# A change to a kernel

A Trainium2 kernel in raw Bass. Each change is traced through the code before it is run; then its result is given, and at the end why.

## The inputs

From the reference program:

~~~python
D_MODEL = 1024
BATCH = 1
SEQ = 512
DEPTH = 1
CHUNK = 64
Q_BLOCK = 128
PLE_DIM = 256
D_FF = 4 * D_MODEL
EPS = 1e-6
GLA_HEADS = 4
GLA_DK = D_MODEL // 16
GLA_DV = D_MODEL // 8
GLA_GATE_RANK = 16
GLA_TAU = 16.0
GLA_WIDTH = GLA_HEADS * GLA_DV
MLA_HEADS = 8
MLA_NOPE = 64
MLA_ROPE = 32
MLA_V = 64
MLA_QK = MLA_NOPE + MLA_ROPE
MLA_Q_RANK = 256
MLA_KV_RANK = 128
MLA_WIDTH = MLA_HEADS * MLA_V
ROPE_THETA = 10000.0
D_MIX = GLA_WIDTH + MLA_WIDTH
IN_SPLITS = (GLA_HEADS * GLA_DK, GLA_HEADS * GLA_DK, GLA_WIDTH, GLA_GATE_RANK,
             GLA_WIDTH, MLA_Q_RANK, MLA_KV_RANK, MLA_ROPE)
D_IN = (GLA_HEADS * GLA_DK * 2 + GLA_WIDTH * 2 + GLA_GATE_RANK
        + MLA_Q_RANK + MLA_KV_RANK + MLA_ROPE)
DEPTH_2 = 2
N_MIXERS = 2
POOL_WINDOWS = (2, 4, 8, 16)
POOL_GROUPS = len(POOL_WINDOWS)
POOL_GW = D_MODEL // POOL_GROUPS
N_HEADS = 16
HEAD_DIM = D_MODEL // N_HEADS
LEFT_CHUNKS = 8
BAND_CHUNKS = LEFT_CHUNKS + 1
BAND = BAND_CHUNKS * CHUNK
REL_CLIP = 256
def setup_inputs(seed=0):
    out = dict(first_inputs(seed))
    for name, value in second_inputs(seed + 1).items():
        if name != "x":
            out[name + "_2"] = value
    return out
def setup_inputs(seed=0):
    import zlib
    import numpy as np
    out = dict(_drawn_inputs(seed))
    spreads = {}
    factors = {'gla_gate_b': 2.862,
     'mla_q_norm': 5.756,
     'mla_kv_norm': 3.155,
     'qk_norm_q': 5.426,
     'qk_norm_k': 5.377,
     'ple_norm': 4.417,
     'b_ple_gate': 4.48,
     'mix_norm_2': 5.76,
     'ffn_norm_2': 4.712,
     'pool_b_2': 4.63,
     'attn_q_norm_2': 8.0,
     'attn_k_norm_2': 8.0,
     'attn_rel_bias_2': 8.0,
     'ffn_conv_b_2': 6.759}
    for name, (base, spread) in spreads.items():
        noise = np.random.default_rng([zlib.crc32(name.encode()), seed]).standard_normal(out[name].shape)
        drawn = base * np.exp(spread * noise) if base else spread * noise
        out[name] = __import__('jax').numpy.asarray(drawn.astype(out[name].dtype))
    for name, factor in factors.items():
        out[name] = (out[name] * factor).astype(out[name].dtype)
    return out
~~~

## The kernel

This version passes the check below. Parts that the changes do not touch are left out, as marked.

~~~python
import math
from contextlib import ExitStack
import numpy as np
import concourse.bass as bass
from concourse import mybir
F = mybir.dt.float32
R = mybir.dt.float32r
I32 = mybir.dt.int32
ALU = mybir.AluOpType
MUL, ADD, SUB, MAX, MIN, POW = ALU.mult, ALU.add, ALU.subtract, ALU.max, ALU.min, ALU.pow
AF = mybir.ActivationFunctionType
AX = mybir.AxisListType
P = 128
S = 512
D = 1024
NT = 4
EPS = 1e-6
UE = 2048
NR, NW, NH = 2, 3, 10
GH, GK, GV = 4, 64, 128
MH, MN, MR, MV, MQ, MK = 8, 64, 32, 64, 96, 100
# ... lines 22 to 32 left out
C_ID, C_ONE, C_HALF, C_SCAN, C_IF, C_SEEN, C_ZERO = 0, 128, 256, 384, 896, 912, 914
NCC = 916
# ... lines 35 to 77 left out
MIXED = UNIT["wout", 0]
# ... lines 79 to 83 left out
    def mark(self, *name):
        self.n += 1
        if self.known:
            assert self.value[name] == self.n, name
        else:
            assert name not in self.value, name
            self.value[name] = self.n
        return self.sem, 1
# ... lines 92 to 99 left out
    def wait_ge(self, *tokens):
        for sem, n in tokens:
            if self.passed.get(id(sem), 0) < n:
                self.e.wait_ge(sem, n)
                self.passed[id(sem)] = n
# ... lines 105 to 110 left out
class Arena:
    def __init__(self, nc, at, end):
        self.nc, self.at, self.end = nc, at, end
    def tile(self, name, shape, dt=F):
        t = self.over(name, shape, self.at, dt)
        size = 4
        for n in shape[1:]:
            size *= n
        self.at += (size + 31) // 32 * 32
        assert self.at <= self.end, (name, self.at, self.end)
        return t
    def over(self, name, shape, at, dt=F):
        return self.nc.alloc_sbuf_tensor_at(name, shape, dt, offset=at)
class Kit:
    pass
def memory(nc, ctx):
    k = Kit()
    a = Arena(nc, (nc.sbuf_base + 63) // 64 * 64, nc.sbuf_usable_end)
    k.bank = [ctx.enter_context(nc.psum_tensor(f"bank{i}", [P, 512], F)) for i in range(8)]
    k.cst = a.tile("cst", [P, NCC])
# ... lines 131 to 140 left out
    wl_at = a.at
    k.WL = [a.tile(f"WL{i}", [P, UE], R) for i in range(NW)]
    k.rb = a.tile("rb", [P, S])
    k.sq = [a.tile(f"sq{i}", [P, S]) for i in range(2)]
    dg_at = a.at
    k.dg = a.tile("dg", [P, 4, P])
    k.t2s = [a.tile(f"t2s{i}", [P, S]) for i in range(2)]
# ... lines 148 to 150 left out
    k.acc = k.dg[:, :, :].rearrange("p q n -> p (q n)")
    k.ident = k.cst[:, C_ID:C_ID + P]
    k.ones = k.cst[:, C_ONE:C_ONE + P]
# ... lines 154 to 159 stand in the diff
    low_at = a.at
    k.low = a.tile("low", [64, S])
    k.el = a.tile("el", [P, 2, 8])
# ... lines 163 to 165 left out
    k.qm = a.tile("qm", [P, MH, 4, MK])
    km_at = a.at
    k.km = a.tile("km", [P, MH, 4, MK])
    k.OM = [a.over(f"OM{p}", [P, S], km_at + 4 * 8 * MK * p, R) for p in range(4)]
    k.msk = a.tile("msk", [P, 7, P], I32)
    k.vm = a.tile("vm", [P, 4, 512])
# ... lines 172 to 174 left out
    k.tmp = a.over("tmp", [P, 6 * S], cqb_at)
    k.posi = a.tile("posi", [P, 4], I32)
    k.posf = a.tile("posf", [P, 4])
    k.rq3 = a.tile("rq3", [P, 8])
# ... lines 179 to 187 stand in the diff
    k.krot = a.over("krot", [P, 4, MR], shared + 4 * 128)
    k.krs = a.over("krs", [P, 4, MR], shared + 4 * 256)
    k.krp = a.over("krp", [P, 4, 4, 16], shared + 4 * 384)
    k.ks = a.over("ks", [P, 4], shared + 4 * 640)
    k.qT = [a.over(f"qT{i}", [P, S], x_at + 4 * S * i) for i in range(4)]
    k.kT = [a.over(f"kT{i}", [P, S], x_at + 4 * S * (4 + i)) for i in range(4)]
# ... lines 194 to 200 stand in the diff
    a.at = base
    k.HH = [a.tile(f"HH{i}", [P, S], R) for i in range(NH)]
# ... lines 203 to 217 left out
    a.at = inner
    k.cvs = [a.tile(f"cvs{i}", [P, S]) for i in range(2)]
    a.at = base
# ... lines 221 to 226 left out
    k.qs = a.tile("qs_", [P, 512])
# ... lines 228 to 236 left out
    def semaphore(name):
        return ctx.enter_context(nc.semaphore(name))
    k.MM = Count(semaphore("product_done"))
    k.WHI = Count(semaphore("weights_high"))
    k.WLO = Count(semaphore("weights_low"))
    k.ACT = Count(semaphore("scalar_done"))
    k.DVE = Count(semaphore("vector_done"))
    k.POOL = Count(semaphore("pool_done"))
# ... lines 245 to 250 left out
    k.arrived = {name: semaphore(f"{name}_in") for name in ("cst", "par", "gw2", "msk", "row", "pos", "pe", "rel", "ev", "band", "gains")}
# ... lines 252 to 349 left out
ATTEND = [s for p in range(0, 8, 2) for s in (((p, 0), (p, 2)), ((p, 3),), ((p, 1), (p + 1, 1)), ((p + 1, 0), (p + 1, 2)),
                                              ((p + 1, 3),))]
def pieces(u):
    out, at = [], 0
    for p, q in ATTEND[u]:
        out.append((len(out), p, q, at, (q + 1) * P))
        at += (q + 1) * P
    return out
def valued(s):
    out = [(s - 1, x) for x in pieces(s - 1)[1:] if ATTEND[s - 1][0][0] != x[1]] if s % 5 == 3 else []
    return out + [(s, x) for x in pieces(s) if ATTEND[s][0][0] == x[1]]
def attend_order():
# ... lines 362 to 371 left out
    def group():
        nonlocal done, n
        blk, q, half = groups[done]
# ... lines 375 to 400 left out
    for _ in range(20):
        low()
        group()
    steps, last = len(ATTEND), 11
    parts, tail = [(m, i) for m in range(8) for i in range(2)], steps + 2 - last
    for s in range(steps + 3):
# ... lines 407 to 425 left out
        else:
            for m, i in parts[16 * (s - last - 1) // tail:16 * (s - last) // tail]:
# ... lines 428 to 434 left out
def fill_order():
    out = [("squares", 0, q) for q in range(NT)]
    out += [("root", 0, 0)] + [("squares", 1, q) for q in range(NT)] + [("shared", 1, 0), ("root", 1, 0), ("angles", 0, 0)]
# ... lines 438 to 446 stand in the diff
def tensor_program(k, e):
    w = Waits(e)
    bank, cst, ones, ident, AH, AL, dg, sq = k.bank, k.cst, k.ones, k.ident, k.AH, k.AL, k.dg, k.sq
    MM, ACT, DVE, POOL, WLO = k.MM, k.ACT, k.DVE, k.POOL, k.WLO
    free = [[] for _ in range(8)]
# ... lines 452 to 467 left out
    def product(u, kc, c, b, ks=range(8), ends=(0, 7)):
# ... lines 469 to 473 left out
    def norm_sums(i, added, *rest):
        w.wait_ge(added, arrived(k, "cst"), *free[7], *rest[1:])
        for q in range(NT):
            t = e.matmul(bank[7][:, q:q + 1], dg[:, q, :], ones[:, 0:1], start=True, stop=not rest, skip_group_check=True)
            if rest:
                t = e.matmul(bank[7][:, q:q + 1], rest[0][:, q * P:(q + 1) * P], ones[:, 0:1], start=False, stop=True,
                             skip_group_check=True)
        t.then_inc(*MM.mark("sums", i))
        free[7] = [DVE("m4", i)]
# ... lines 483 to 485 left out
        free[7] = [ACT("rb", i)]
# ... lines 487 to 519 left out
    for _ in range(ZEROS):
# ... lines 521 to 535 left out
    free[0], free[1], free[2], free[3] = [DVE("low")], [DVE("c", 2)], [DVE("c", 0)], [DVE("c", 1)]
# ... lines 537 to 549 left out
        free[b] = [DVE("gq", i)]
# ... lines 551 to 553 left out
    free[6] = [DVE("mq3")]
# ... lines 555 to 557 left out
    for q in range(NT):
        for n in range(2):
            b = next_bank(6)
            w.wait_ge(*free[b])
            cs = slice(384 * n, 384 * n + 384)
# ... lines 563 to 571 left out
    for q in range(NT):
        for n in range(2):
            b = next_bank(6)
            w.wait_ge(*free[b])
            cs = slice(512 * n, 512 * n + 512)
            triple_t(bank[b][:, :], k.cqH[:, 2, q * P:(q + 1) * P], k.cqL[:, 2, q * P:(q + 1) * P],
                     a[:, 0, cs], l[:, 0, cs], True, True).then_inc(*in_bank(b, "ukv", q, n))
# ... lines 579 to 584 left out
    free[6] = [ACT("krb")]
# ... lines 586 to 591 left out
        free[b] = [DVE("gx", j)]
    u = UNIT["gk", 0]
    w.wait_ge(WLO(u))
    for i in range(2):
        b = next_bank(6)
        w.wait_ge(*free[b])
        product(u, 8, i, b).then_inc(*in_bank(b, "gk", i))
        free[b] = [DVE("gk", i)]
    MM.also("unit", u)
    bs = [next_bank(6) for _ in range(NT)]
    for half in range(2):
        u = UNIT["gv", half]
        a, l = split_view(k, u, 4)
        w.wait_ge(WLO(u))
        for q in range(NT):
            rows = slice(q * P, (q + 1) * P)
            w.wait_ge(*free[bs[q]])
            for c in range(4):
                t = triple_t(bank[bs[q]][:, :], AH[:, 4 * half + c, rows], AL[:, 4 * half + c, rows], a[:, c, :], l[:, c, :],
                             half == 0 and c == 0, half == 1 and c == 3)
            t.then_inc(*in_bank(bs[q], "gv", half, q))
# ... lines 613 to 619 stand in the diff
        w.wait_ge(DVE("norm1", 3) if x else DVE("rope", 0), POOL("seen"), *free[b])
        for c in range(NT):
            t = e.transpose(bank[b][0:MK, c * P:(c + 1) * P], (k.qm, k.km)[x][:, g, c, :], ident)
        t.then_inc(*in_bank(b, "head", x, g))
        free[b] = [ACT("head", x, g)]
    def gate_part(i):
        first = sum(GATED[x] for x in GATED if x < i)
        for n in range(first, first + GATED[i]):
            h, c = divmod(n, 8)
            u = UNIT["gr", h // 2]
            a, l = split_view(k, u, 8)
            cols = slice(h % 2 * P, h % 2 * P + P)
# ... lines 632 to 634 left out
            if c == 7:
                t.then_inc(*in_bank(2, "gr", h))
# ... lines 637 to 643 stand in the diff
            r0 = 64 * (c % 2)
            if c < 2:
                w.wait_ge(*free[b])
            for hh in range(2):
                h = 2 * j + hh
                t = e.matmul(bank[b][64 * hh:64 * hh + 64, (c // 2) * P:(c // 2 + 1) * P],
                             k.kd[r0:r0 + 64, c // 2, j * P + 64 * hh:j * P + 64 * hh + 64],
                             k.gv[r0:r0 + 64, c // 2, h * GV:(h + 1) * GV], start=True, stop=True, skip_group_check=True)
            if c in (5, 6):
                t.then_inc(*MM.mark("state", j, c % 2))
# ... lines 654 to 719 stand in the diff
        cols = slice(m % 4 * P, m % 4 * P + P)
        b = (3, 2, 0, 1)[m % 4]
        w.wait_ge(WLO(u), *free[b])
        for c in range(4):
            w.wait_ge(DVE("ol", 4 + c))
            t = triple(bank[b][:, :], a[:, c, cols], l[:, c, cols], k.OM[c][:, :], k.LM[c][:, :], c == 0, c == 3)
        t.then_inc(*in_bank(b, "res", 1, m))
        free[b] = [DVE("x", 1, m)]
        MM.also("unit", u)
    def outputs(j):
        ob = (4, 5) if j == 0 else (6, 4)
        w.wait_ge(DVE("kept", 6, j, 1))
        for hh in range(2):
            h = 2 * j + hh
            w.wait_ge(*free[ob[hh]])
            for q in range(NT):
# ... lines 736 to 742 stand in the diff
                cs = slice(c * 64, c * 64 + 64)
                t = e.matmul(bank[ob[hh]][:, cs], k.ST[rows, j, c - 1, :], k.dd[rows, j, cs], start=False, stop=True,
                             skip_group_check=True)
                if c == 7:
                    t.then_inc(*MM.mark("og", 2 * j + hh))
                    free[ob[hh]] = [ACT("og", 2 * j + hh)]
    def out_sums(h):
# ... lines 750 to 752 left out
        for q in range(NT):
            t = e.matmul(bank[7][:, 4 * h + q:4 * h + q + 1], sq[h % 2][:, q * P:(q + 1) * P], ones[:, 0:1],
                         start=True, stop=True, skip_group_check=True)
        t.then_inc(*MM.mark("osum", h))
# ... lines 757 to 766 left out
    free[7] = [DVE("mg", 0)]
# ... lines 768 to 771 left out
    free[7] = [DVE("mg", 1)]
# ... lines 773 to 804 left out
        free[b] = [DVE("x", 16, x)]
# ... lines 806 to 820 left out
        free[b] = [DVE("x", n, m)]
# ... lines 822 to 824 left out
    for step, *x in mlp_order():
        if step == "open":
            w.wait_ge(WLO(UNIT["up", 0]))
            bs = [next_bank(7), next_bank(7)]
# ... lines 829 to 863 left out
        free[b] = [ACT("proj", m)]
# ... lines 865 to 875 left out
        free[b] = [DVE("pg", m)]
# ... lines 877 to 880 left out
    def mix_rows(q, b, groups):
        rows = slice(q * P, (q + 1) * P)
# ... lines 883 to 888 left out
    for half in range(2):
        bs = [next_bank(7) for _ in range(NT)]
# ... lines 891 to 909 left out
        free[b] = [DVE("x", 7, m)]
# ... lines 911 to 961 left out
    bs, wo = [0] * NT, UNIT["wo", 0]
# ... lines 963 to 974 left out
    for step, *x in attend_order():
# ... lines 976 to 1025 left out
        elif step == "values":
# ... lines 1027 to 1033 left out
            todo = valued(s)
# ... lines 1035 to 1053 left out
    bs = (3, 4, 0, 1)
# ... lines 1055 to 1058 left out
        free[bs[x]] = [DVE("x", 15, x)]
# ... lines 1060 to 1062 left out
        free[b] = [DVE("x", 15, 4 + x)]
# ... lines 1064 to 1066 left out
def scalar_program(k, e):
    w = Waits(e)
    bank, cst, par, X, AH, sq, t2s = k.bank, k.cst, k.par, k.X, k.AH, k.sq, k.t2s
    MM, ACT, DVE, POOL, WHI = k.MM, k.ACT, k.DVE, k.POOL, k.WHI
# ... lines 1071 to 1075 left out
        before = [v for v in range(u) if SLOT_OF[v] == SLOT_OF[u]]
# ... lines 1077 to 1090 left out
    def half_split(u):
        raw, h, _, _ = half_of(k, u)
        w.wait_ge(loaded(k, u))
        e.activation(h, raw, AF.Copy).then_inc(*WHI.mark(u))
    def piece_split(u, x):
        raw, h, _, _ = piece_of(k, u, x)
# ... lines 1097 to 1106 left out
        elif c in (4, 5):
# ... lines 1108 to 1124 left out
    def fill(n):
        for _ in range(n):
            step, i, q = next(fills, ("", 0, 0))
            if step == "squares":
                w.wait_ge(DVE("km", q) if i else DVE("qm", q, 1))
                if i or q > 1:
                    w.wait_ge(DVE("zsum", *divmod(4 * i + q - 2, 4)))
# ... lines 1132 to 1142 left out
    for q in range(NT):
        w.wait_ge(MM("ukv", q, 1), POOL("rq3"))
        e.activation(k.vm[:, q, :], bank[k.where["ukv", q, 1]][:, :], AF.Copy, scale=k.rq3[:, 4 + q:5 + q]).then_inc(*ACT.mark("vm", q))
# ... lines 1146 to 1148 left out
    e.activation(k.kr[:, :, :], bank[6][:, 0:128].rearrange("p (q d) -> p q d", d=MR), AF.Copy).then_inc(*ACT.mark("krb"))
    fill(7)
    split(7)
    gx, ge = (t2s[0], sq[0]), (t2s[1], sq[1])
    for j in range(2):
        w.wait_ge(DVE("gx", j), DVE("cl", 1), MM("csum", 2))
        e.activation(ge[j][:, :], gx[j][:, :], AF.Abs).then_inc(*ACT.mark("gabs", j))
    for j in range(2):
        w.wait_ge(ACT("gabs", j))
        e.activation(ge[j][:, :], ge[j][:, :], AF.Exp, scale=-1.0).then_inc(*ACT.mark("gexp", j))
    for j in range(2):
        w.wait_ge(ACT("gexp", j))
        e.activation(ge[j][:, :], ge[j][:, :], AF.Ln, bias=1.0).then_inc(*ACT.mark("gln", j))
    split(8)
    split(9)
    w.wait_ge(DVE("zsum", 1, 3))
# ... lines 1165 to 1171 stand in the diff
        x = 2 * (u % 2) + hh
# ... lines 1173 to 1184 stand in the diff
    def quarter(u, x):
        n = PLAN[u][2] // 4
        w.wait_ge(loaded(k, u), MM("unit", UNIT["gr", 0]))
        e.activation(k.WH[SLOT_OF[u]][:, x * n:x * n + n], k.RAW[RAW_OF[u]][:, x * n:x * n + n], AF.Copy).then_inc(
# ... lines 1189 to 1232 stand in the diff
    for j in range(2):
        ob = (4, 5) if j == 0 else (6, 4)
        for hh in range(2):
            w.wait_ge(MM("og", 2 * j + hh))
# ... lines 1237 to 1243 stand in the diff
    for h in range(GH):
        w.wait_ge(DVE("gained", h), MM("gr", 3))
        e.activation(AH[:, h, :], k.AT[:, h, :], AF.Copy).then_inc(*ACT.mark("oh", h))
    split(UNIT["up", 0])
    w.wait_ge(MM("ospread", 3), MM("osum", 3))
    for n, m in enumerate(TILES):
# ... lines 1250 to 1258 left out
    e.activation(k.pH[:, :, :], k.pe_x[:, :, :], AF.Copy).then_inc(*ACT.mark("pH"))
# ... lines 1260 to 1262 left out
    for step, *x in mlp_order():
# ... lines 1264 to 1267 left out
        elif step == "rest":
# ... lines 1269 to 1273 left out
            e.activation(t2s[i][:, :], k.t1s[i][:, 0:S], AF.Square).then_inc(*ACT.mark("usq", m))
            w.wait_ge(ACT("usq", m))
            free_high("down", m, 2, lambda m: m // 8)
            e.activation(k.HH[m % NH][:, :], t2s[i][:, :], AF.Copy).then_inc(*ACT.mark("hh", "down", m))
# ... lines 1278 to 1354 left out
    for step, *x in attend_order():
        if step == "high":
            split(*x)
        elif step == "v":
            blk, q = x
            w.wait_ge(MM("qkv", blk, 1, q), r4_done)
            e.activation(k.v2[:, q, (blk - 4) * 512:(blk - 3) * 512], bank[k.where["qkv", blk, 1, q]][:, :], AF.Copy,
                         scale=k.r4[:, q:q + 1]).then_inc(*ACT.mark("v2", blk, q))
# ... lines 1363 to 1401 left out
def vector_program(k, e):
    w = Waits(e)
    bank, cst, par, X, AH, AL, dg, ident = k.bank, k.cst, k.par, k.X, k.AH, k.AL, k.dg, k.ident
    rb, t2s, sq, where = k.rb, k.t2s, k.sq, k.where
    MM, ACT, DVE, POOL, WHI, WLO = k.MM, k.ACT, k.DVE, k.POOL, k.WHI, k.WLO
# ... lines 1407 to 1413 left out
    def quarter(u, x):
        n, j = PLAN[u][2] // 4, SLOT_OF[u]
        cols = slice(x * n, x * n + n)
        w.wait_ge(WHI(u) if x == 3 else WHI("quarter", u, x))
        e.tensor_tensor(k.WL[j][:, cols], k.RAW[RAW_OF[u]][:, cols], k.WH[j][:, cols].bitcast(F), SUB).then_inc(
            *(WLO.mark(u) if x == 3 else WLO.mark("quarter", u, x)))
# ... lines 1420 to 1441 left out
        raw, h, l, _ = half_of(k, u)
# ... lines 1443 to 1445 left out
        raw, h, l, _ = piece_of(k, u, x)
# ... lines 1447 to 1454 left out
        elif c in (4, 5):
# ... lines 1456 to 1478 left out
        e.scalar_tensor_tensor(k.gq[:, i, :], bank[where["gq", i]][:, :], GK ** -0.5, rb[:, :], MUL, MUL).then_inc(*DVE.mark("gq", i))
# ... lines 1480 to 1500 left out
    def angles():
        ang, nn, r0, r1, _, _, sc = (k.trig[:, i, :, :].rearrange("p q f -> p (q f)") for i in range(7))
# ... lines 1503 to 1522 left out
        e.tensor_scalar(r1, r0, math.pi / 2, None, ADD).then_inc(*DVE.mark("quarter"))
        w.wait_ge(DVE("quarter"))
        e.tensor_scalar(sc, r1, math.pi, TWO_PI, ALU.is_gt, MUL).then_inc(*DVE.mark("over"))
# ... lines 1526 to 1529 left out
    def fill(n):
        for _ in range(n):
# ... lines 1532 to 1586 left out
            elif step == "turn2":
# ... lines 1588 to 1590 left out
                e.tensor_tensor(y2, t[:, 2], t[:, 3], ADD).then_inc(*DVE.mark("rope", i))
# ... lines 1592 to 1599 left out
    gx, ge = (t2s[0], sq[0]), (t2s[1], sq[1])
    for j in range(2):
        w.wait_ge(MM("gate", j), ACT("csq", 2), DVE("cl", 2), MM("csum", 2))
        e.tensor_scalar(gx[j][:, :], bank[where["gate", j]][:, :], gain(PC_GB, j), None, ADD).then_inc(*DVE.mark("gx", j))
    fill(4)
    for i in range(2):
        w.wait_ge(MM("gk", i))
        e.scalar_tensor_tensor(k.gk[:, i, :], bank[where["gk", i]][:, :], 1.0, rb[:, :], MUL, MUL).then_inc(*DVE.mark("gk", i))
# ... lines 1608 to 1610 left out
    for j in range(2):
        w.wait_ge(ACT("gln", j))
        e.scalar_tensor_tensor(gx[j][:, :], gx[j][:, :], 0.0, ge[j][:, :], MIN, SUB).then_inc(*DVE.mark("gate", j))
    fill(4)
# ... lines 1615 to 1627 stand in the diff
                w.wait_ge((k.arrived["msk"], 16), WLO(UNIT["gr", 1]))
                e.tensor_tensor(o, bank[b][:, :].rearrange("p (q n) -> p q n", q=4), m, MUL).then_inc(*DVE.mark("kept", lv, j, hh))
                continue
# ... lines 1631 to 1666 stand in the diff
            if c == 0:
# ... lines 1668 to 1734 stand in the diff
        w.wait_ge((k.x_in[m], 32))
        add_to_x(1, m, bank[where["res", 1, m]][:, :], MM("res", 1, m))
    def mean_out(i):
        w.wait_ge(MM("osum", 2 * i + 1))
        e.tensor_scalar(k.mg[:, 8 * i:8 * i + 8], bank[7][:, 8 * i:8 * i + 8], 1.0 / GV, EPS, MUL, ADD).then_inc(*DVE.mark("mg", i))
# ... lines 1740 to 1743 left out
    def out_diagonal(h):
        w.wait_ge(POOL("rg", h // 2))
# ... lines 1746 to 1749 left out
        e.tensor_tensor(d, ident[:, None, :].to_broadcast([P, 4, P]), r[:, :, None].to_broadcast([P, 4, P]), MUL).then_inc(
# ... lines 1751 to 1755 left out
    def low_out(h):
        w.wait_ge(ACT("oh", h))
        e.tensor_tensor(AL[:, h, :], k.AT[:, h, :], AH[:, h, :].bitcast(F), SUB).then_inc(*DVE.mark("ol", h))
# ... lines 1759 to 1937 left out
    for step, *x in attend_order():
# ... lines 1939 to 1959 left out
        elif step == "largest":
            i, = x
            for hh in range(2):
# ... lines 1963 to 1966 left out
                for j, p, _, at, n in pieces(i):
                    h = 2 * p + hh
                    w.wait_ge((k.gb_in[h % 4], 32 * (h // 4 + 1)))
                    t = e.tensor_tensor_reduce(out=k.pb2[y][:, at:at + n], in0=bank[3 + hh][:, at:at + n],
                                               in1=k.Gb[h % 4][:, 512 - n:512], scale=-0.125, scalar=3.0e38, op0=ADD, op1=MIN,
                                               accum_out=k.st2[:, y, j, 0:1])
# ... lines 1973 to 2002 left out
def pool_program(k, e):
    w = Waits(e)
    cst, sq = k.cst, k.sq
    MM, ACT, DVE, POOL, WLO = k.MM, k.ACT, k.DVE, k.POOL, k.WLO
    def half(n):
        return cst[:, C_HALF:C_HALF + n]
# ... lines 2009 to 2031 left out
        e.tensor_tensor(k.rn[:, i, :], k.mn[:, i, :], half(32), POW).then_inc(*POOL.mark("rn", i))
# ... lines 2033 to 2070 left out
def sync_program(k, e):
    w = Waits(e)
    MM, DVE, WHI, WLO = k.MM, k.DVE, k.WHI, k.WLO
    def load(u):
        n = PLAN[u][2]
        before = [v for v in range(u) if RAW_OF[v] == RAW_OF[u]]
        if before:
            w.wait_ge(WLO(before[-1]))
        if u == UNIT["up", 0]:
            w.wait_ge(DVE("ol", 3))
# ... lines 2081 to 2083 left out
    def load_half(u):
        raw, _, _, src = half_of(k, u)
        e.dma_start(raw, src).then_inc(k.raw_full[u], 16)
    def load_piece(u, x):
        raw, _, _, src = piece_of(k, u, x)
# ... lines 2089 to 2100 left out
    e.dma_start(k.gw2[:, :], k.GW2).then_inc(k.arrived["gw2"], 16)
    attention = UNIT["qkv", 0]
    for u in range(3, attention + 4):
# ... lines 2104 to 2110 stand in the diff
        if h >= 4:
            p = (h - 4) // 2
            w.wait_ge(DVE("s2", 5 * (p // 2) + (4 if p % 2 else 2), h % 2))
# ... lines 2114 to 2117 left out
    for h in range(4):
        bias(h)
# ... lines 2120 to 2131 left out
def build(nc, W, XT, PT, PV, ROW, GW2, POS, REL, CST, MSK, BND, OUT):
    with ExitStack() as ctx:
# ... lines 2134 to 2141 left out
        def _(e):
            sync_program(k, e)
        @block.tensor
        def _(e):
            tensor_program(k, e)
        @block.vector
        def _(e):
            vector_program(k, e)
        @block.scalar
        def _(e):
            scalar_program(k, e)
        @block.gpsimd
        def _(e):
# ... lines 2155 to 2240 left out
~~~

## The check

Each version is built for the chip and then run in the instruction-level simulator with its race detector on. The run must end, and the outputs must be finite and agree with the reference within bounds. A version can fail by a data race, a semaphore race, a deadlock, NaN or inf, wrong values, a read of memory that it has not written, or a refusal by the build. The simulator fills memory that was never written with NaN and refuses most reads of bytes that still belong to an earlier tile. The race detector takes semaphore waits and drains, with what follows from them, as order. Queue order serves between TensorE's matmuls and transposes, except in the row-tile case below; on another engine it does not order a compute instruction's write after an earlier compute instruction's read, whatever the distance. It also counts as data races, when nothing orders them, two engines on one PSUM bank and 32-partition quadrant, reads included; two matmuls from different row tiles of one tiling mode into one bank and quadrant; and two Pool instructions in which different Q7 cores both read or both write the same 16 partitions, the cores being counted from each operand's start partition. A wait on an engine's compute instruction covers its earlier compute instructions. Most reads of SBUF or PSUM bytes last written under another tensor's name are refused, padding included.

## Change 1, to the kernel above

~~~diff
--- before.py
+++ after.py
@@ -154,6 +154,7 @@
     base = a.at
     k.gq = a.tile("gq", [P, 2, S])
     k.gk = a.tile("gk", [P, 2, S])
+    gsil_at = a.at
     k.gsil = a.tile("gsil", [P, 4, S])
     k.gv = a.tile("gv", [P, 4, 512])
     k.gw2 = a.tile("gw2", [16, 256])
@@ -179,9 +180,10 @@
     k.mq3 = a.tile("mq3", [P, 8])
     k.rn = a.tile("rn", [P, 2, 32])
     k.mn = a.tile("mn", [P, 2, 32])
-    k.st1 = a.tile("st1", [P, 6, 4])
+    k.st1 = a.tile("st1", [P, 6, 2, 4])
     k.trig = k.acc.rearrange("p (i q f) -> p i q f", i=8, q=4)
-    k.gb = [a.over("gb0", [P, S], dg_at), a.over("gb1", [P, S], low_at)]
+    k.gb = a.over("gb", [P, 2, S], dg_at)
+    k.pt1 = [a.over("pt1", [P, S], low_at), k.t2s[1]] + k.sq
     k.LM = [a.over(f"LM{p}", [P, S], qm_at + 4 * 8 * MK * p, R) for p in range(4)]
     shared = cqb_at + 4 * 2048
     k.kr = a.over("kr", [P, 4, MR], shared)
@@ -194,7 +196,7 @@
     slot = SLOT_OF[UNIT["gv", 1]]
     k.AT = a.over("AT", [P, GH, S], raw_at + RAW_OF[UNIT["gr", 1]] * UE * 4)
     k.qt = a.over("qt_", [P, 2, S], wl_at + slot * UE * 4)
-    k.kt = a.over("kt_", [P, 2, S], wl_at + slot * UE * 4 + 2 * S * 4)
+    k.kt = [a.over("kt0_", [P, 2, S], wl_at + slot * UE * 4 + 2 * S * 4), a.over("kt1_", [P, 2, S], gsil_at + 2 * S * 4)]
     k.kd = a.over("kd", [P, 4, 256], wh_at + slot * UE * 4)
     k.dd = a.over("dd", [P, 2, S], wh_at + slot * UE * 4 + 4 * 256 * 4)
     k.ST = a.over("ST", [P, 2, 7, P], al_at)
@@ -438,9 +440,13 @@
     out += [(step, i, 0) for i in range(2) for step in ("tables", "turn1", "turn2")]
     return out + [("norm", 1, q) for q in range(NT)]
 ZEROS = 9
-def mla_steps():
-    return [(i, *divmod(i, NT)) for i in range(2 * MH + 3)]
-GATED = {i: 1 if i in (-1, 0, 2 * MH - 1, 2 * MH) else 2 for i in range(-1, 2 * MH + 1)}
+HEADS = {0: ((0, 2), (0, 3)), 1: ((1, 2), (1, 3)), 3: ((0, 4), (0, 5)), 4: ((1, 4), (1, 5)),
+         5: ((0, 6), (0, 7)), 6: ((1, 6), (1, 7))}
+LEVEL_AT = {1: 4, 2: 5, 3: 6, 4: 8, 5: 9, 6: 10}
+GATED = {-1: 1, 0: 2, 1: 2, 2: 3, 3: 3, 4: 2, 5: 3, 6: 2, 7: 3, 8: 2, 9: 1, 10: 4, 11: 4}
+STEPS1 = 10
+def level_at(s):
+    return next((lv for lv in LEVEL_AT if LEVEL_AT[lv] == s), None)
 def gate_ends(i):
     n = sum(GATED[x] for x in GATED if x <= i)
     return n // 8 - 1 if i in GATED and n // 8 > (n - GATED[i]) // 8 else None
@@ -613,7 +619,6 @@
             if half:
                 free[bs[q]] = [ACT("gv", q)]
         MM.also("unit", u)
-    levels = [(lv, j) for lv in range(7) for j in range(2)]
     pb = [k.tmp[:, i * 512:(i + 1) * 512] for i in range(6)]
     ptb = k.t2s + sq
     def head(x, g, b):
@@ -637,7 +642,7 @@
                 free[2] = [DVE("gr", h)]
                 MM.also("unit", u)
     def states(j):
-        bs = ((2, 7), (0, 1))[j]
+        bs = ((3, 7), (0, 1))[j]
         w.wait_ge(ACT("kd", j))
         for c in (0, 2, 4, 6, 1, 3, 5):
             b = bs[c % 2]
@@ -654,66 +659,82 @@
         free[bs[0]], free[bs[1]] = [DVE("state", j, 6)], [DVE("state", j, 5)]
     for n, (x, g) in enumerate(((0, 0), (0, 1), (1, 0), (1, 1))):
         head(x, g, (2, 4, 5, 6)[n])
+    def kturns():
+        w.wait_ge(DVE("kdec"), *free[3], *free[7])
+        for j in range(2):
+            for r in range(NT):
+                t = e.transpose(bank[(3, 7)[j]][:, r * P:(r + 1) * P], k.kt[0][:, j, r * P:(r + 1) * P], ident)
+            t.then_inc(*MM.mark("kturn", j))
+        free[3], free[7] = [ACT("kd", 0)], [ACT("kd", 1)]
+    def level(lv, j):
+        n, at = (64, 256 * j) if lv else (P, 0)
+        for r in range(NT):
+            for hh in range(2):
+                rows = slice(64 * hh, 64 * hh + 64)
+                q = k.qt[rows, j, 256 * (lv % 2) + r * n:256 * (lv % 2) + (r + 1) * n] if lv else k.gq[rows, j, r * n:(r + 1) * n]
+                t = e.matmul(bank[(7, 3)[hh]][:, at + r * n:at + (r + 1) * n], (k.kt[lv % 2] if lv else k.gk)[rows, j, r * P:(r + 1) * P],
+                             q, start=True, stop=True, skip_group_check=True)
+                if r == 3:
+                    t.then_inc(*MM.mark("level", lv, j, hh))
     gate_part(-1)
-    for i, p, q in mla_steps():
-        if i < 4 * NT:
-            n = (q + 1) * P
-            for hh in range(2):
-                g, y = 2 * p + hh, 2 * (p % 2) + hh
-                w.wait_ge(ACT("head", 0, g), ACT("head", 1, g), *free[hh])
-                e.matmul(bank[hh][:, 0:n], k.qT[y][0:MK, q * P:(q + 1) * P], k.kT[y][0:MK, 0:n], start=True, stop=True).then_inc(
-                    *MM.mark("s1", i, hh))
-                free[hh] = [DVE("s1", i, hh)]
+    for i in range(STEPS1 + 3):
+        if i < STEPS1:
+            for p, q in ATTEND[i]:
+                for hh in range(2):
+                    w.wait_ge(ACT("head", 0, 2 * p + hh), ACT("head", 1, 2 * p + hh))
+            w.wait_ge(*free[0], *free[1])
+            for x, p, q, at, n in pieces(i):
+                for hh in range(2):
+                    y = 2 * (p % 2) + hh
+                    t = e.matmul(bank[hh][:, at:at + n], k.qT[y][0:MK, q * P:(q + 1) * P], k.kT[y][0:MK, 0:n], start=True, stop=True,
+                                 skip_group_check=True)
+                    if x == len(ATTEND[i]) - 1:
+                        t.then_inc(*MM.mark("s1", i, hh))
+                        free[hh] = [DVE("s1", i, hh)]
         u = i - 2
-        if 0 <= u < 4 * NT:
+        if 0 <= u < STEPS1:
             for hh in range(2):
                 w.wait_ge(DVE("pn1", u, hh), *free[4 + hh])
-                for c in range(u % NT + 1):
+                for c in range(NT):
                     t = e.transpose(bank[4 + hh][:, c * P:(c + 1) * P], pb[2 * (u % 3) + hh][:, c * P:(c + 1) * P], ident)
                 t.then_inc(*MM.mark("t1", u, hh))
                 free[4 + hh] = [ACT("pt1", u, hh)]
-        u = i - 3
-        if u >= 0:
-            pp, qq = divmod(u, NT)
-            if qq == 0:
-                w.wait_ge(*free[6])
-            w.wait_ge(ACT("vm", 3))
-            for c in range(qq + 1):
-                for hh in range(2):
-                    h, y = 2 * pp + hh, 2 * (u % 2) + hh
-                    w.wait_ge(ACT("pt1", u, hh))
-                    t = e.matmul(bank[6][64 * hh:64 * hh + 64, qq * P:(qq + 1) * P], k.vm[:, c, h * 64:(h + 1) * 64],
-                                 ptb[y][:, c * P:(c + 1) * P], start=c == 0, stop=c == qq, skip_group_check=True)
-                    if c == qq:
-                        t.then_inc(*MM.mark("o1", u, hh))
-            if qq == 3:
-                free[6] = [DVE("ol", 4 + pp)]
-        if i < 3 * NT:
-            head(q % 2, 2 * p + 2 + q // 2, 7)
+        s = i - 3
+        if s >= 0:
+            p = ATTEND[s][0][0]
+            if s % 5 in (0, 3):
+                w.wait_ge(ACT("vm", 3), *free[6])
+            for hh in range(2):
+                w.wait_ge(ACT("pt1", s, hh))
+            todo = valued(s)
+            for u, (_, _, q, at, _) in todo:
+                for c in range(q + 1):
+                    for hh in range(2):
+                        h, y = 2 * p + hh, 2 * (u % 2) + hh
+                        t = e.matmul(bank[6][64 * hh:64 * hh + 64, q * P:(q + 1) * P], k.vm[:, c, h * 64:(h + 1) * 64],
+                                     k.pt1[y][:, at + c * P:at + (c + 1) * P], start=c == 0, stop=c == q, skip_group_check=True)
+                        if c == q == todo[-1][1][2]:
+                            t.then_inc(*MM.mark("o1", s, hh))
+            if s % 5 in (2, 4):
+                free[6] = [DVE("ol", 4 + p)]
+        for n, (x, g) in enumerate(HEADS.get(i, ())):
+            head(x, g, (7, 3)[n])
         if i in GATED:
             gate_part(i)
-        u = i - 1
-        if u in (0, 1):
-            w.wait_ge(DVE("kdec", u), *free[3])
-            for r in range(NT):
-                t = e.transpose(bank[3][:, r * P:(r + 1) * P], k.kt[:, u, r * P:(r + 1) * P], ident)
-            t.then_inc(*MM.mark("kturn", u))
-            free[3] = [ACT("kd", u)]
-        elif 2 <= u < 16:
-            lv, j = levels[u - 2]
-            ks, qs, n = (k.kt, k.qt, 64) if lv else (k.gk, k.gq, P)
-            w.wait_ge(*([DVE("decayed", lv, j)] if lv else [DVE("gq", j), DVE("gk", j)]), *free[7], *free[3])
-            for r in range(NT):
-                cs = slice(r * n, (r + 1) * n)
-                for hh in range(2):
-                    rows = slice(64 * hh, 64 * hh + 64)
-                    t = e.matmul(bank[(7, 3)[hh]][:, cs], ks[rows, j, r * P:(r + 1) * P], qs[rows, j, cs],
-                                 start=True, stop=True, skip_group_check=True)
-                    if r == 3:
-                        t.then_inc(*MM.mark("level", lv, j, hh))
-            free[7], free[3] = [DVE("kept", lv, j, 0)], [DVE("kept", lv, j, 1)]
-        elif u in (16, 17):
-            states(u - 16)
+        lv = level_at(i)
+        if i == 1:
+            kturns()
+        elif i in (2, 3):
+            w.wait_ge(DVE("gq", i - 2), DVE("gk", i - 2), *free[7], *free[3])
+            level(0, i - 2)
+            free[7], free[3] = [DVE("kept", 0, i - 2, 0)], [DVE("kept", 0, i - 2, 1)]
+        elif lv:
+            w.wait_ge(DVE("decayed", lv), *free[7], *free[3])
+            for j in range(2):
+                level(lv, j)
+            free[7], free[3] = [DVE("kept", lv, 1, 0)], [DVE("kept", lv, 1, 1)]
+        elif i > STEPS1:
+            states(i - STEPS1 - 1)
     def attended(m):
         u = UNIT["wout", m // 4]
         a, l = split_view(k, u, 4)
@@ -736,7 +757,7 @@
                 cs = slice(q * P, (q + 1) * P)
                 e.matmul(bank[ob[hh]][:, cs], k.gv[:, q, h * GV:(h + 1) * GV], k.AT[:, h, cs], start=q == 0, stop=True,
                          skip_group_check=True)
-        w.wait_ge(DVE("state", j, 6), DVE("qdec", j))
+        w.wait_ge(DVE("state", j, 6), DVE("qdec"))
         for c in range(1, 8):
             for hh in range(2):
                 rows = slice(64 * hh, 64 * hh + 64)
@@ -1165,7 +1186,6 @@
     for q in range(NT):
         w.wait_ge(MM("gv", 1, q))
         e.activation(k.gv[:, q, :], bank[k.where["gv", 1, q]][:, :], AF.Copy, scale=k.r4[:, q:q + 1]).then_inc(*ACT.mark("gv", q))
-    levels = [(lv, j) for lv in range(7) for j in range(2)]
     pb = [k.tmp[:, i * 512:(i + 1) * 512] for i in range(6)]
     ptb = t2s + sq
     def turned_weights(name, b, u, n, hh, old):
@@ -1173,12 +1193,13 @@
         w.wait_ge(MM(f"t{name}", u, hh))
         if old >= 0:
             w.wait_ge(MM(f"o{name}", old, hh))
-        e.activation(ptb[x][:, 0:n], bank[b + hh][:, 0:n], AF.Copy).then_inc(*ACT.mark(f"pt{name}", u, hh))
+        to = (k.pt1 if name == "1" else ptb)[x]
+        e.activation(to[:, 0:n], bank[b + hh][:, 0:n], AF.Copy).then_inc(*ACT.mark(f"pt{name}", u, hh))
     def head(x, g):
         y = 2 * (g // 2 % 2) + g % 2
         w.wait_ge(MM("head", x, g), DVE("al", 0, 7))
         if g > 3:
-            w.wait_ge(MM("s1", 4 * (g // 2 - 2) + 3, g % 2))
+            w.wait_ge(MM("s1", 4 if g // 2 == 3 else 2, g % 2))
         e.activation((k.qT, k.kT)[x][y][0:MK, :], bank[k.where["head", x, g]][0:MK, :], AF.Copy,
                      scale=par[0:MK, PC_QK + x:PC_QK + x + 1]).then_inc(*ACT.mark("head", x, g))
     w.wait_ge((k.arrived["par"], 16))
@@ -1189,44 +1210,46 @@
             *(WHI.mark(u) if x == 3 else WHI.mark("quarter", u, x)))
     for x, g in ((0, 0), (0, 1), (1, 0), (1, 1)):
         head(x, g)
-    for j in range(2):
-        w.wait_ge(DVE("last", j))
-        e.activation(k.dd[:, j, :], k.dd[:, j, :], AF.Exp, scale=1.0 / 16).then_inc(*ACT.mark("elast", j))
-    for i, p, q in mla_steps():
+    decays = k.dd[:, :, :].rearrange("p j n -> p (j n)")
+    w.wait_ge(DVE("last"))
+    e.activation(decays, decays, AF.Exp, scale=1.0 / 16).then_inc(*ACT.mark("elast"))
+    for i in range(STEPS1 + 3):
         u = i - 2
-        if 0 <= u < 4 * NT:
+        if 0 <= u < STEPS1:
             for hh in range(2):
-                turned_weights("1", 4, u, (u % NT + 1) * P, hh, u - 2)
-        if i < 3 * NT:
-            head(q % 2, 2 * p + 2 + q // 2)
-        if i < 4 * NT:
-            n = (q + 1) * P
+                turned_weights("1", 4, u, S, hh, u - 1 if u % 5 == 4 else u - 2)
+        for x, g in HEADS.get(i, ()):
+            head(x, g)
+        if i < STEPS1:
+            w.wait_ge(DVE("neg1", i))
             for hh in range(2):
-                y, r = 2 * (i % 3) + hh, 8 * q + 2 * p + hh
-                w.wait_ge(DVE("neg1", i))
-                e.activation(pb[y][:, 0:n], pb[y][:, 0:n], AF.Exp, bias=k.st1[:, y, 1:2], scale=k.rn[:, 0, r:r + 1],
-                             accum_out=k.st1[:, y, 2:3]).then_inc(*ACT.mark("p1", i, hh))
-        u = i - 3
-        if u >= 0 and u % NT == 3:
-            w.wait_ge(MM("o1", u, 1))
-            e.activation(k.OM[u // NT][:, :], bank[6][:, :], AF.Copy).then_inc(*ACT.mark("oh", 4 + u // NT))
-        u = i - 1
-        if 2 <= u < 14 and levels[u][0]:
-            lv, j = levels[u]
-            w.wait_ge(DVE("diff", lv, j))
-            e.activation(k.dd[:, j, :], k.dd[:, j, :], AF.Exp, scale=1.0 / 16).then_inc(*ACT.mark("decay", lv, j))
-        if u in (0, 1):
-            w.wait_ge(MM("kturn", u), MM("gv", 1, 3))
-            e.activation(k.kd[:, :, u * P:(u + 1) * P], bank[3][:, :].rearrange("p (q n) -> p q n", q=4), AF.Copy).then_inc(
-                *ACT.mark("kd", u))
-        if u in (14, 15):
-            j = u - 14
-            e.activation(k.el[:, j, :], k.gb[j][:, :].rearrange("p (n w) -> p n w", w=64)[:, :, 63:64].rearrange("p n o -> p (n o)"),
-                         AF.Exp, scale=1.0 / 16).then_inc(*ACT.mark("el", j))
-            w.wait_ge(DVE("decayed", 6, j))
-            e.activation(k.dd[:, j, :], k.gb[j][:, :], AF.Exp, scale=1.0 / 16).then_inc(*ACT.mark("efirst", j))
-        if 9 <= i <= 12:
-            quarter(MIXED, i - 9)
+                y = 2 * (i % 3) + hh
+                for x, p, q, at, n in pieces(i):
+                    r = 8 * q + 2 * p + hh
+                    t = e.activation(pb[y][:, at:at + n], pb[y][:, at:at + n], AF.Exp, bias=k.st1[:, y, x, 1:2],
+                                     scale=k.rn[:, 0, r:r + 1], accum_out=k.st1[:, y, x, 2:3])
+                t.then_inc(*ACT.mark("p1", i, hh))
+        s = i - 3
+        if s >= 0 and s % 5 in (2, 4):
+            p = ATTEND[s][0][0]
+            w.wait_ge(MM("o1", s, 1))
+            e.activation(k.OM[p][:, :], bank[6][:, :], AF.Copy).then_inc(*ACT.mark("oh", 4 + p))
+        lv = level_at(i + 2)
+        if lv:
+            w.wait_ge(DVE("diff", lv))
+            e.activation(decays, decays, AF.Exp, scale=1.0 / 16).then_inc(*ACT.mark("decay", lv))
+        if i == 1:
+            for j in range(2):
+                w.wait_ge(MM("kturn", j), MM("gv", 1, 3))
+                e.activation(k.kd[:, :, j * P:(j + 1) * P], bank[(3, 7)[j]][:, :].rearrange("p (q n) -> p q n", q=4), AF.Copy).then_inc(
+                    *ACT.mark("kd", j))
+        if i == LEVEL_AT[6]:
+            e.activation(k.el[:, :, :], k.gb[:, :, :].rearrange("p j (n w) -> p j n w", w=64)[:, :, :, 63], AF.Exp,
+                         scale=1.0 / 16).then_inc(*ACT.mark("el"))
+            w.wait_ge(DVE("decayed", 6))
+            e.activation(decays, k.gb[:, :, :].rearrange("p j n -> p (j n)"), AF.Exp, scale=1.0 / 16).then_inc(*ACT.mark("efirst"))
+        if 6 <= i <= 9:
+            quarter(MIXED, i - 6)
     split(MIXED + 1)
     w.wait_ge(DVE("gr", 3))
     e.activation(k.gsil[:, :, :], k.gsil[:, :, :], AF.Silu).then_inc(*ACT.mark("sil"))
@@ -1237,7 +1260,7 @@
             e.activation(k.AT[:, 2 * j + hh, :], bank[ob[hh]][:, :], AF.Copy).then_inc(*ACT.mark("og", 2 * j + hh))
         for hh in range(2):
             h = 2 * j + hh
-            w.wait_ge(ACT("og", h), *([MM("osum", h - 2)] if j else [MM("o1", 4 * 4 - 1, 1)]))
+            w.wait_ge(ACT("og", h), *([MM("osum", h - 2)] if j else [MM("o1", STEPS1 - 1, 1)]))
             e.activation(sq[hh][:, :], k.AT[:, h, :], AF.Square).then_inc(*ACT.mark("osq", h))
     split(UNIT["wout", 2], MM("og", 3))
     split(UNIT["wout", 3])
@@ -1615,13 +1638,14 @@
     split(8)
     for j in range(2):
         w.wait_ge(DVE("gate", j), DVE("ropes", 1), MM("gate", 1))
-        e.tensor_tensor_scan(k.gb[j][:, :], cst[:, C_SCAN:C_SCAN + S], gx[j][:, :], 0.0, MUL, ADD).then_inc(*DVE.mark("scan", j))
-    levels = [(lv, j) for lv in range(7) for j in range(2)]
+        if j == 1:
+            w.wait_ge(DVE("scan", 0))
+        e.tensor_tensor_scan(k.gb[:, j, :], cst[:, C_SCAN:C_SCAN + S], gx[j][:, :], 0.0, MUL, ADD).then_inc(*DVE.mark("scan", j))
     pb = [k.tmp[:, i * 512:(i + 1) * 512] for i in range(6)]
     def keep(lv, j):
         for hh in range(2):
             b, h = (7, 3)[hh], 2 * j + hh
-            w.wait_ge(MM("level", lv, j, hh))
+            w.wait_ge(MM("level", lv, 1 if lv else j, hh))
             if lv == 0:
                 o = k.AT[:, h, :].rearrange("p (q n) -> p q n", q=4)
                 m = k.msk[:, 0, None, :].to_broadcast([P, 4, P])
@@ -1631,36 +1655,33 @@
             B = LEVELS[lv - 1]
             o = k.AT[:, h, :].rearrange("p (q n w) -> p q n w", q=4, w=2 * B)[:, :, :, B:2 * B]
             m = k.msk[:, lv, :].rearrange("p (n w) -> p n w", w=2 * B)[:, None, :, B:2 * B].to_broadcast([P, 4, 64 // B, B])
-            d = bank[b][:, 0:256].rearrange("p (q n w) -> p q n w", q=4, w=B)
+            d = bank[b][:, 256 * j:256 * j + 256].rearrange("p (q n w) -> p q n w", q=4, w=B)
             w.wait_ge(DVE("kept", lv - 1, j, hh))
             e.copy_predicated(o, m, d).then_inc(*DVE.mark("kept", lv, j, hh))
-    def decayed(lv, j):
-        if lv == 0:
-            return
+    flat = lambda z, width: z[:, :, :].rearrange("p j (n w) -> p (j n) w", w=width)
+    def decayed(lv):
         B = LEVELS[lv - 1]
-        half = lambda z: z.rearrange("p (n w) -> p n w", w=2 * B)
-        dv = half(k.dd[:, j, :])
-        w.wait_ge(ACT("decay", lv, j), MM("level", lv - 1, j, 1) if lv > 1 else MM("kturn", j))
-        e.tensor_tensor(k.qt[:, j, 0:256].rearrange("p (n w) -> p n w", w=B), half(k.gq[:, j, :])[:, :, B:2 * B], dv[:, :, B:2 * B], MUL)
-        e.tensor_tensor(half(k.kt[:, j, :])[:, :, 0:B], half(k.gk[:, j, :])[:, :, 0:B], dv[:, :, 0:B], MUL).then_inc(
-            *DVE.mark("decayed", lv, j))
-    def decay(lv, j):
-        if lv == 0:
-            return
+        half = lambda z: z[:, :, :].rearrange("p j (n w) -> p j n w", w=2 * B)
+        q, d, z = k.qt[:, :, 256 * (lv % 2):256 * (lv % 2) + 256].rearrange("p j (n w) -> p j n w", w=B), half(k.dd), k.kt[lv % 2]
+        w.wait_ge(ACT("decay", lv))
+        w.wait_ge(MM("level", lv - 2, 1, 1) if lv > 2 else MM("kturn", 1))
+        e.tensor_tensor(q, half(k.gq)[:, :, :, B:2 * B], d[:, :, :, B:2 * B], MUL)
+        keys = slice(0, 2 * B if lv == 1 else B)
+        e.tensor_tensor(flat(z, 2 * B)[:, :, keys], flat(k.gk, 2 * B)[:, :, keys], flat(k.dd, 2 * B)[:, :, keys], MUL).then_inc(
+            *DVE.mark("decayed", lv))
+    def decay(lv):
         B = LEVELS[lv - 1]
-        bv = k.gb[j][:, :].rearrange("p (n w) -> p n w", w=2 * B)
-        dv = k.dd[:, j, :].rearrange("p (n w) -> p n w", w=2 * B)
-        ref = bv[:, :, B - 1:B].to_broadcast([P, S // (2 * B), B])
-        w.wait_ge(DVE("decayed", lv - 1, j) if lv > 1 else DVE("kdec", j))
+        bv, dv = flat(k.gb, 2 * B), flat(k.dd, 2 * B)
+        ref = bv[:, :, B - 1:B].to_broadcast([P, S // B, B])
+        w.wait_ge(DVE("decayed", lv - 1) if lv > 1 else DVE("kdec"))
         e.tensor_tensor(dv[:, :, B:2 * B], bv[:, :, B:2 * B], ref, SUB)
-        e.tensor_tensor(dv[:, :, 0:B], ref, bv[:, :, 0:B], SUB).then_inc(*DVE.mark("diff", lv, j))
-    def last(j):
-        bv = k.gb[j][:, :].rearrange("p (n w) -> p n w", w=64)
-        w.wait_ge(DVE("scan", j), MM("gv", 1, 3))
-        e.tensor_tensor(k.dd[:, j, :].rearrange("p (n w) -> p n w", w=64), bv[:, :, 63:64].to_broadcast([P, 8, 64]), bv, SUB).then_inc(
-            *DVE.mark("last", j))
+        e.tensor_tensor(dv[:, :, 0:B], ref, bv[:, :, 0:B], SUB).then_inc(*DVE.mark("diff", lv))
+    def last():
+        bv = flat(k.gb, 64)
+        w.wait_ge(DVE("scan", 1), MM("gv", 1, 3))
+        e.tensor_tensor(flat(k.dd, 64), bv[:, :, 63:64].to_broadcast([P, 16, 64]), bv, SUB).then_inc(*DVE.mark("last"))
     def chain(j):
-        bs = ((2, 7), (0, 1))[j]
+        bs = ((3, 7), (0, 1))[j]
         for c in range(7):
             o = bank[bs[c % 2]][:, (c // 2) * P:(c // 2 + 1) * P]
             w.wait_ge(MM("state", j, 0), MM("state", j, 1)) if c else w.wait_ge(MM("state", j, 0))
@@ -1668,67 +1689,73 @@
                 w.wait_ge(MM("gr", 3))
                 t = e.tensor_copy(k.ST[:, j, 0, :], o)
             else:
-                w.wait_ge(DVE("state", j, c - 1), ACT("el", j))
+                w.wait_ge(DVE("state", j, c - 1), ACT("el"))
                 t = e.scalar_tensor_tensor(k.ST[:, j, c, :], k.ST[:, j, c - 1, :], k.el[:, j, c:c + 1], o, MUL, ADD)
             t.then_inc(*DVE.mark("state", j, c))
-    def divided(i, n):
-        y, st = 2 * (i % 3), k.st1
+    def divided(i):
+        y, st, m = 2 * (i % 3), k.st1, len(ATTEND[i])
         w.wait_ge(ACT("p1", i, 1))
-        e.reciprocal(st[:, y:y + 2, 3], st[:, y:y + 2, 2]).then_inc(*DVE.mark("inv1", i))
+        e.reciprocal(st[:, y:y + 2, 0:m, 3], st[:, y:y + 2, 0:m, 2]).then_inc(*DVE.mark("inv1", i))
         w.wait_ge(DVE("inv1", i))
         for hh in range(2):
-            e.tensor_scalar(pb[y + hh][:, 0:n], pb[y + hh][:, 0:n], st[:, y + hh, 3:4], None, MUL).then_inc(
-                *DVE.mark("pn1", i, hh))
+            z = pb[y + hh]
+            for x, _, _, at, n in pieces(i):
+                t = e.tensor_scalar(z[:, at:at + n], z[:, at:at + n], st[:, y + hh, x, 3:4], None, MUL)
+            t.then_inc(*DVE.mark("pn1", i, hh))
+    def largest(i):
+        y = 2 * (i % 3)
+        for hh in range(2):
+            w.wait_ge(MM("s1", i, hh))
+            if i > 2:
+                w.wait_ge(MM("t1", i - 3, hh), DVE("pn1", i - 3, hh))
+            for x, _, _, at, n in pieces(i):
+                t = e.tensor_tensor_reduce(out=pb[y + hh][:, at:at + n], in0=bank[hh][:, at:at + n], in1=zeros.to_broadcast([P, n]),
+                                           scale=1.0, scalar=-3.0e38, op0=ADD, op1=MAX, accum_out=k.st1[:, y + hh, x, 0:1])
+            t.then_inc(*DVE.mark("s1", i, hh))
+        w.wait_ge(DVE("s1", i, 1), POOL("rn", 0))
+        for x, p, q, _, _ in pieces(i):
+            r = 8 * q + 2 * p
+            t = e.scalar_tensor_tensor(k.st1[:, y:y + 2, x, 1], k.st1[:, y:y + 2, x, 0], -1.0, k.rn[:, 0, r:r + 2], MUL, MUL)
+        t.then_inc(*DVE.mark("neg1", i))
     zeros = cst[:, C_ZERO:C_ZERO + 1]
-    for j in range(2):
-        last(j)
-    for i, p, q in mla_steps():
+    last()
+    for i in range(STEPS1 + 3):
         h = gate_ends(i - 1)
         if h is not None:
             w.wait_ge(MM("gr", h))
+            if h == 2:
+                w.wait_ge(MM("level", 5, 1, 1))
             e.tensor_tensor(k.gsil[:, h, :], bank[2][:, :], rb[:, :], MUL).then_inc(*DVE.mark("gr", h))
-        if i == 18:
+        if i == STEPS1 + 2:
             chain(0)
-        if 0 <= i - 4 < 14:
-            keep(*levels[i - 4])
-        u = i - 1
-        if 0 <= u < 4 * NT:
-            divided(u, (u % NT + 1) * P)
-        if i < 4 * NT:
-            n = (q + 1) * P
-            y = 2 * (i % 3)
-            for hh in range(2):
-                w.wait_ge(MM("s1", i, hh))
-                if i > 2:
-                    w.wait_ge(MM("t1", i - 3, hh), DVE("pn1", i - 3, hh))
-                e.tensor_tensor_reduce(out=pb[y + hh][:, 0:n], in0=bank[hh][:, 0:n], in1=zeros.to_broadcast([P, n]), scale=1.0,
-                                       scalar=-3.0e38, op0=ADD, op1=MAX, accum_out=k.st1[:, y + hh, 0:1]).then_inc(
-                    *DVE.mark("s1", i, hh))
-            r = 8 * q + 2 * p
-            w.wait_ge(DVE("s1", i, 1), POOL("rn", 0))
-            e.scalar_tensor_tensor(k.st1[:, y:y + 2, 1], k.st1[:, y:y + 2, 0], -1.0, k.rn[:, 0, r:r + 2], MUL, MUL).then_inc(
-                *DVE.mark("neg1", i))
-        u = i - 3
-        if u >= 0 and u % NT == 3:
-            m = 4 + u // NT
-            w.wait_ge(ACT("oh", m))
-            e.tensor_tensor(k.LM[m - 4][:, :], bank[6][:, :], k.OM[m - 4][:, :].bitcast(F), SUB).then_inc(*DVE.mark("ol", m))
-        u = i - 1
-        if 2 <= u and u - 1 < 14:
-            decayed(*levels[u - 1])
-        if 1 <= u < 14:
-            decay(*levels[u])
-        if i in (0, 1):
-            w.wait_ge(ACT("elast", i), MM("gv", 1, 3))
-            e.tensor_tensor(k.kt[:, i, :], k.gk[:, i, :], k.dd[:, i, :], MUL).then_inc(*DVE.mark("kdec", i))
+        lv = level_at(i - 1)
+        if i in (3, 4):
+            keep(0, i - 3)
+        elif lv:
+            for j in range(2):
+                keep(lv, j)
+        if 0 <= i - 1 < STEPS1:
+            divided(i - 1)
+        if i < STEPS1:
+            largest(i)
+        s = i - 3
+        if s >= 0 and s % 5 in (2, 4):
+            p = ATTEND[s][0][0]
+            w.wait_ge(ACT("oh", 4 + p))
+            e.tensor_tensor(k.LM[p][:, :], bank[6][:, :], k.OM[p][:, :].bitcast(F), SUB).then_inc(*DVE.mark("ol", 4 + p))
+        if level_at(i + 1):
+            decayed(level_at(i + 1))
+        if level_at(i + 2):
+            decay(level_at(i + 2))
         if i == 0:
+            w.wait_ge(ACT("elast"), MM("gv", 1, 3))
+            e.tensor_tensor(k.kt[0][:, :, :], k.gk[:, :, :], k.dd[:, :, :], MUL).then_inc(*DVE.mark("kdec"))
             split(9)
-        if u in (15, 16):
-            j = u - 15
-            w.wait_ge(ACT("efirst", j))
-            e.tensor_tensor(k.dd[:, j, :], k.gq[:, j, :], k.dd[:, j, :], MUL).then_inc(*DVE.mark("qdec", j))
-        if 10 <= i <= 13:
-            quarter(MIXED, i - 10)
+        if i == LEVEL_AT[6] + 1:
+            w.wait_ge(ACT("efirst"))
+            e.tensor_tensor(k.dd[:, :, :], k.gq[:, :, :], k.dd[:, :, :], MUL).then_inc(*DVE.mark("qdec"))
+        if 7 <= i <= 10:
+            quarter(MIXED, i - 7)
     chain(1)
     split(MIXED + 1)
     def attended(m):
@@ -2104,7 +2131,7 @@
         load(u)
         if u in (MIXED, MIXED + 1):
             x = u - MIXED
-            w.wait_ge(MM("s1", 11 + 4 * x, 0), MM("s1", 11 + 4 * x, 1))
+            w.wait_ge(MM("s1", 7 + 2 * x, 0), MM("s1", 7 + 2 * x, 1))
             for c in (2 * x, 2 * x + 1, 2 * x + 4, 2 * x + 5):
                 load_x(c)
     def bias(h):
~~~

### Trace

1. Hunks in order.
   - Memory: `gsil_at`; `st1` grows to [P,6,2,4]; `gb` becomes one [P,2,S] tensor at `dg_at`; `pt1` is a four-buffer list with its first at `low_at`; `kt` becomes two tensors, the second over `gsil[:,2:4]`.
   - Schedule: `HEADS`, `LEVEL_AT`, a new `GATED`, `STEPS1 = 10`, with `mla_steps` gone.
   - Tensor: packed `s1`, full-width `t1`, `valued` products in bank 6, heads in banks 7/3, `kturns`, both-j levels, `states(0)` in banks 3/7, `DVE("qdec")`.
   - Scalar: `pt1` targets, head waits, merged exponentials, `quarter` at steps 6 to 9.
   - Vector: scan order, `keep`, `decayed`, `decay`, `last`, `divided`, `largest`, gate wait, quarters at 7 to 10.
   - Sync: X reload waits on `s1` 7 and 9.

2. `gb` is 2·512·4 = 4096 bytes at `dg_at`. `dg` holds 2048, so `gb[:,1,:]` lies exactly on `t2s[0]`, which is `gx[0]`. Does scan 1 overwrite an input still needed? Scan 0 reads `gx[0]`, and scan 1 first does `w.wait_ge(DVE("scan", 0))`. The Scalar read of `gx[0]` (`gabs`) precedes `gln`, which `gate` waited for. The trig bytes in `dg` are covered by `DVE("ropes", 1)`. During the loop nothing else printed uses `t2s[0]`, because `pt1` replaces `ptb` for name "1".

3. `pt1[0]` covers `low`, whose last TensorE readers are the gate products. Its first write, `turned_weights` u=0, waits `MM("t1",0,0)`, later in TensorE order than those products. `pt1[2]` is `gx[1]`, read by scan 1. `t1` waits `pn1`, which follows scan 1 on Vector, so that read is covered too. `t2s[1]` and `sq[1]`, last read by `gate`, close the same way.

4. Packed widths: the five step forms give 128+384, 512, 256+256, 128+384 and 512. Every step fills 512 columns, so four transposes and a copy of S read written bytes only. Ten steps cover pairs 0 to 3, each with q 0 to 3.

5. `valued` by hand. s=0: q0, q2; s=1: q3; s=2: (0,1) only; s=3: the carried (1,1) from u=2, then q0, q2; s=4: q3. The mark condition `c == q == todo[-1][1][2]` hits once in each, since last q values 2, 3, 1, 2, 3 do not repeat within a step. Can u=4 overwrite u=2's buffer too early? `u - 1 if u % 5 == 4` makes it wait on `o1` 3, the product that uses the carried piece. u=9 waits on 8; all other u wait on u−2, their buffer's previous tenant.

6. Would that wait hang? At TensorE i=6, `t1` 4 is issued, then values s=3, needing `pt1` 3 (Scalar i=5) and `free[6]` = `ol` 4 (Vector i=5). Scalar's u=4 copy then goes on. No cycle. `OM[p]` lies at 3200-byte steps on km heads 2p and 2p+1; those heads were transposed before the `o1` awaited.

7. Heads: g 4,5 reuse pair 0's qT/kT and wait `s1` 2, pair 0's last step; g 6,7 wait `s1` 4, pair 1's last. Pair 1 is ready by i=1 for step 2, pair 2 by 4 for step 5, pair 3 by 6 for step 7. For the reload, y 0,1 last serve pair 2 in step 7, and y 2,3 pair 3 in step 9, matching `7 + 2 * x`.

8. Banks 7/3. i=0 and 1: heads; i=1: `kturns` waits ACT heads; i=2: level 0 j=0 waits ACT `kd`; i=3: heads wait `kept(0,0)`, issued at Vector i=3's start, then level 0 j=1 waits those heads' copies. Level 1 at i=4 follows in the same way; heads at 5 wait `kept(1,1,*)`, at the start of Vector i=5. Level 6 is at 10, kept at Vector 11, before `states(0)` at 11. In a level, rows 0–63 always go to bank 7 and rows 64–127 to bank 3, so two row tiles never share a bank. In `states(0)` even c go to bank 3 and odd c to bank 7, again one row tile per bank.

9. `GATED` sums to 32. Cumulative 8 falls at i=2, 16 at 5, 24 at 9, 32 at 11, so `gr` 0 to 3 are evacuated at Vector 3, 6, 10, 12. The next h at TensorE 3, 6, 10 meets evacuations at the start of the same Vector step.

10. The second `kt` on `gsil[:,2:4]`: is it fully written before TensorE reads it? Level 1 uses `slice(0, 2 * B if lv == 1 else B)`, all 512 columns for both j; `kt[0]` is filled by `kdec`. Levels 1, 3, 5 use `kt[1]`. `gr` 2 at Vector 10 would overwrite it, and `w.wait_ge(MM("level", 5, 1, 1))` precedes that write; level 5 was issued at TensorE 9. `gr` 3 is later. Silu then reads bytes last written as `gsil`.

11. Level parity: `decayed(3)` rewrites qt columns 256:512 and `kt[1]` after level 1; `decayed(2)` rewrites `kt[0]` after `kturn` 1. `decay(lv)` waits `decayed(lv-1)` before rewriting `dd`; level 1's waits `kdec`. Vector order for lv 4: decay at 6, decayed at 7, level at 8, keep at 9. For lv 6: 8, 9, 10, 11. Scalar's `decay` 6 is at 8 and `efirst` at 10 waits `decayed` 6. `qdec` at 11 waits `efirst`. Consistent.

12. Shapes: `half(k.gq)` sliced is [P,2,256/B,B], three free dimensions, as is q; the VectorE page names three 3-D patterns for tensor-tensor. `ref` expands to S//B blocks, right for 1024/(2B). `el` gets [P,2,8]. Bank columns `256*j` match `keep`.

13. Statistics: `st1` slot reuse at i waits `pn1` and `t1` of i−3, which imply the Scalar read of column 1. `neg1` waits `s1`(i,1), covering earlier writes. `divided` waits `inv1` before using column 3. Without these waits same-engine reads could be stale, the hazard the VectorE page describes; they are present.

14. `quarter` at Scalar 6 waits `MM("unit", UNIT["gr", 0])`, finished at TensorE 5. Its load is issued before Sync's `s1` 7 wait. Slot tables and any left-out uses of renamed marks are not shown, so nothing is concluded from them. Space grows by 96 bytes.

15. No fault is found on the printed lines. The riskiest new access is `gr` 2 and 3 writing over `kt[1]`, closed by the level-5 wait; the next is scan 1 over `t2s[0]`, closed by the scan-0 wait. The forecast is that the version passes.

Verdict before the run: it passes the check (chance of passing: 84 in 100).

### Result

The version passed the check. It also gave the right result on a Trainium2 chip.

## Why change 1 passed

A near version failed with a data race:

~~~text
PsumBankConflict: PSUM bank conflict (core 0): DVE READ(bank7) and the earlier PE WRITE(bank7) both use PSUM bank 7, partitions 0-31, and nothing orders them: the earlier instruction is PE instruction #578 and engine DVE is only synchronized with PE instructions through #570.
Prior Instruction I-1224 :  PE Matmult out=[dt.float32@bank7_set+448:[[512, 128], [1, 64]]] in=[dt.float32@qt__117_set+960:[[1024, 64], [1, 64]], dt.float32@kt1__119_set+896:[[1024, 64], [1, 128]]] start_tensor_calc=True stop_tensor_calc=True tile_size=(64, 128) tile_position=(0, 0)  update:S[product_done]++1
[cut]
~~~

From that version to this one:

~~~diff
--- before.py
+++ after.py
@@ -1646,5 +1646,5 @@
         for hh in range(2):
             b, h = (7, 3)[hh], 2 * j + hh
-            w.wait_ge(MM("level", lv, j, hh))
+            w.wait_ge(MM("level", lv, 1 if lv else j, hh))
             if lv == 0:
                 o = k.AT[:, h, :].rearrange("p (q n) -> p q n", q=4)
~~~

The place most easily broken is `keep`. For lv above 0, `level(lv, j)` now runs for both j in one step, and both halves share banks 7 and 3, at columns `256 * j`. Vector's read of the j = 0 half must therefore wait for the j = 1 writes, although the columns are disjoint. `MM("level", lv, 1 if lv else j, hh)` does that.

The near version waited on `MM("level", lv, j, hh)`. For j = 0, hh = 0 that mark precedes the j = 1 write by eight matmuls: the hh = 1 one at r = 3, then seven of j = 1. The message has exactly this gap, #578 against #570. The named write is j = 1, r = 3, hh = 0: column 448 = 256 + 3·64, qt 960 = 512 + 256 + 192, kt1 896 = 512 + 384, row tile (0, 0). `kt1` makes it an odd level.

The rule, stated by the check, the message and the PSUM page, is that two engines may not touch one bank and quadrant unordered, whatever the columns. The PSUM page reports the error and wrong data on trn2. The near version on a chip: not run.

The trace in hindsight. The forecast was right, but the deciding wait was not examined. Step 8 gives the steps at which levels are written and kept, and step 12 says only that columns `256*j` match `keep`; neither asks which mark `keep` waits on while j = 1 still writes bank 7. Step 15 ranks the `gsil` overlay and scan 1 as riskiest instead. Step 14 leaves slot tables and unseen uses of renamed marks open; the pass shows that they break nothing in this check, and the chip run gave the right result.

To carry over. When a change puts two matmul groups into different columns of one PSUM bank and quadrant and issues them together, check that every Vector read of the first group waits for the last write of the second, since disjoint columns do not prevent a bank conflict.
